# A change to a kernel

A Trainium2 kernel in Tile. Each change is traced through the code before it is run; then its result is given, and at the end why.

## The inputs

From the reference program:

~~~python
D_MODEL = 1024
BATCH = 1
SEQ = 1024
DEPTH = 2
CHUNK = 64
N_MIXERS = 2
MLA_HEADS = 8
MLA_Q_LORA = 512
MLA_KV_LORA = 256
MLA_NOPE = 128
MLA_ROPE = 64
MLA_V = 128
ROPE_THETA = 10000.0
Q_BLOCK = 128
ML_HEADS = 4
ML_DV = D_MODEL // ML_HEADS
ML_DK = ML_DV // 2
D_FF = 2816
CONV_W = 3
EPS = 1e-6
N_MLA_LAYERS = (DEPTH + N_MIXERS - 1) // N_MIXERS
N_ML_LAYERS = DEPTH // N_MIXERS
kernel_name = "hybrid_mla_mlstm_convffn_adaln"
~~~

The reference program's inputs, by name, type and shape:

~~~text
x: float32 [1, 1024, 1024]
c: float32 [1, 1024]
positions: int32 [1, 1024]
mod_w: float32 [2, 1024, 6144]
mod_b: float32 [2, 6144]
mla_w_in: float32 [1, 1024, 832]
mla_q_norm: float32 [1, 512]
mla_w_q_up: float32 [1, 512, 1536]
mla_kv_norm: float32 [1, 256]
mla_w_kv_up: float32 [1, 256, 2048]
mla_w_out: float32 [1, 1024, 1024]
ml_w_in: float32 [1, 1024, 3080]
ml_b_gates: float32 [1, 8]
ml_head_norm: float32 [1, 1024]
ml_w_out: float32 [1, 1024, 1024]
ffn_w_up: float32 [2, 1024, 5632]
ffn_conv_w: float32 [2, 3, 2816]
ffn_conv_b: float32 [2, 2816]
ffn_w_down: float32 [2, 2816, 1024]
final_norm: float32 [1024]
~~~

## The kernel

This version passes the check below. Parts that the changes do not touch are left out, as marked.

~~~python
import math
from contextlib import ExitStack
import numpy as np
import concourse.bass as bass
import concourse.tile as tile
from concourse import mybir
from concourse.masks import make_identity
from concourse._compat import with_exitstack
F32 = mybir.dt.float32
F32R = mybir.dt.float32r
I32 = mybir.dt.int32
AF = mybir.ActivationFunctionType
ALU = mybir.AluOpType
AX = mybir.AxisListType
P = 128
D = 1024
S = 1024
KT = D // P
WIN = 832
HS = 512
# ... lines 21 to 23 left out
FT = 22
# ... lines 25 to 32 left out
DVA = 258
# ... lines 34 to 48 left out
AHEAD, LOOK, RAWS, MRAWS = 4, (7, 5), 5, 2
# ... lines 50 to 81 left out
def trunk_kernel(ctx: ExitStack, tc: tile.TileContext, xT, pos, c_d, cols_d, mod_w, win, winT, w0, w1, wf, wd, out):
# ... lines 83 to 85 left out
    def nm(s):
        n_names[0] += 1
        return f"{s}_{n_names[0]}"
# ... lines 89 to 97 left out
    wst, wp, wbufs, wraws = None, None, 3, 2
    ctx.callback(lambda: wst and wst.close())
    def open_weights(bufs, raws):
        nonlocal wst, wp, wbufs, wraws
        if wst is not None:
            wst.close()
        wst, wp = phase("wp")
        wbufs, wraws = bufs, raws
    def block(i, shape, dt, name):
        return blk.tile(shape, dt, tag=f"b{i}", name=nm(name))
# ... lines 108 to 130 left out
    def unit(src, w=1024):
        raw = wp.tile([P, 1024], F32, tag="wraw", bufs=wraws, name=nm("wraw"))[:, 0:w]
        nc.sync.dma_start(raw, src)
        hi = wp.tile([P, 1024], F32R, tag="whi", bufs=wbufs, name=nm("whi"))[:, 0:w]
        lo = wp.tile([P, 1024], F32R, tag="wlo", bufs=wbufs, name=nm("wlo"))[:, 0:w]
        act.activation(hi, raw, AF.Copy)
        dve.tensor_tensor(lo, raw, hi.bitcast(F32), ALU.subtract)
        return hi, lo
# ... lines 139 to 145 left out
    def turns():
        for e in list(queue):
# ... lines 148 to 161 left out
    def later(n, fn, key):
        queue.append([n, fn, key])
    def need(key):
        while any(e[2] is key for e in queue):
            e = next(e for e in queue if e[2] is key)
            queue.remove(e)
            e[1]()
    def mod_dot(l, i, raw, c=None):
        return dve.scalar_tensor_tensor(raw, raw, 1.0, crow if c is None else c, ALU.mult, ALU.mult, accum_out=modc[l][:, i:i + 1])
    def mod_bias(l, i, n=1):
        mc, b = modc[l][:, i:i + n], COL[f"mb{l}"] + i
        dve.scalar_tensor_tensor(mc, mc, 1.0 if i // 8 in (1, 4) else 0.0, cols_at(b, n), ALU.add, ALU.add)
    def mod_steps(parts, raw_tile, c=None):
        for l, j in parts:
            for k in range(KT):
                raw = raw_tile()
                nc.sync.dma_start(raw, mod_w[l, j * 8 + k])
                yield
                tc.keep_in_program_order(mod_dot(l, j * 8 + k, raw, c))
            mod_bias(l, j * 8, KT)
    class Squares:
# ... lines 183 to 188 left out
        def keep(self, x):
            sq = self.sq()
            act.activation(sq, x, AF.Square)
            self.more.append(sq)
        def add(self, x, **kw):
# ... lines 194 to 197 left out
            else:
# ... lines 199 to 201 left out
                pin(eng.tensor_tensor(self.t, self.t, sq, ALU.add))
    def rstd_cols(ssq, n, ps=None):
# ... lines 204 to 211 left out
        with tc.high_priority():
            dve.tensor_scalar(var[:, 0:nt], st[:, 0:nt], 1.0 / n, EPS, ALU.mult, ALU.add)
# ... lines 214 to 220 left out
    def rstd_later(ssq, n, key, then, wait=None, ps=None, turn=AFTER_RSTD):
        def cols_():
            rstd = rstd_cols(ssq, n, ps)
            later(turn, lambda: then(to_rows(rstd, ssq.w, ps)), key)
        later(wait or AFTER_SSQ, cols_, key)
    def norm_k(p, x, rb, l, j, k, hhi, hlo):
        sh = modc[l][:, j * 8 + k:j * 8 + k + 1]
        sc = modc[l][:, (j + 1) * 8 + k:(j + 1) * 8 + k + 1]
        t = p.tile([P, 1024], F32, tag="raw", bufs=RAWS, name=nm("nt"))[:, 0:HS]
        dve.scalar_tensor_tensor(t, x[:, k, :], sc, rb, ALU.mult, ALU.mult)
        act.activation(hhi[:, k, :], t, AF.Identity, bias=sh)
        dve.scalar_tensor_tensor(hlo[:, k, :], t, sh, hhi[:, k, :].bitcast(F32), ALU.add, ALU.subtract)
# ... lines 233 to 237 left out
    def h_tiles(hf):
        return [block(HB[hf][i], [P, KT, HS], F32R, "h") for i in range(2)]
    def gate_x(x, m, ps, l, j):
        g = modc[l][:, j * 8 + m:j * 8 + m + 1]
        with tc.high_priority():
            dve.scalar_tensor_tensor(x, ps, g, x, ALU.mult, ALU.add)
# ... lines 244 to 254 left out
    xs = [block(0, [P, KT, HS], F32, "x"), None]
    h = [[block(2 + i, [P, KT, HS], F32R, "h") for i in range(2)], None]
    sraw = block(4, [P, 4, D], F32, "sraw")
    wraw = block(5, [P, 4, WIN], F32, "wraw")
# ... lines 259 to 264 left out
    def load_k(k):
# ... lines 266 to 268 left out
        nc.sync.dma_start(wraw[:, k % 4, :], win[k])
        load_x(0, k)
    def prepare(k):
        hi, lo = us[k]
        raw = wraw[:, k % 4, :]
        mod_dot(0, 8 + k, sraw[:, k % 4, :])
        mod_bias(0, 8 + k)
        act.activation(hi[:, 0:WIN], raw, AF.Copy)
        scaled(0, k)
        for o, c0, c1 in ((lo, 0, 768), (hi[:, WIN:896], 768, WIN)):
            dve.tensor_tensor(o, raw[:, c0:c1], hi[:, c0:c1].bitcast(F32), ALU.subtract)
    def scaled(hf, k):
        sc = modc[0][:, 8 + k:9 + k]
        hi, lo = halves(h, hf, k)
        act.activation(hi, xs[hf][:, k, :], AF.Copy, scale=sc)
        dve.scalar_tensor_tensor(lo, xs[hf][:, k, :], sc, hi.bitcast(F32), ALU.mult, ALU.subtract)
# ... lines 285 to 295 left out
    def rope_tables(scr):
# ... lines 297 to 301 left out
        act.activation(ang, pi, AF.Copy, scale=col("invf"))
# ... lines 303 to 306 left out
        act.activation(n1, n1, AF.Copy, scale=2048.0)
        dve.tensor_tensor(n2, n, n1, ALU.subtract)
        for v, part in ((n1, PI1), (n2, PI1), (n1, PI2), (n2, PI2), (n, PI3)):
            dve.scalar_tensor_tensor(ang, v, -part, ang, ALU.mult, ALU.add)
# ... lines 311 to 325 left out
    def x_rows(hf):
        def keep_rb(rb):
            rbs[hf] = p0.tile([P, HS], F32, tag="rbs", bufs=2, name=nm("rbs"))
            act.activation(rbs[hf], rb, AF.Copy)
# ... lines 330 to 335 left out
    cs_d = rope_tables(block(1, [P, 6 * 256], F32, "rt"))
# ... lines 337 to 340 left out
    ssq[0].add(xs[0][:, 0, :])
    rows, shrow, inb = [], None, cst.tile([P, 7], F32, name="inb")
    def load_row():
        r = len(rows)
        if r < KT + 7:
            i = r % 6
            rows.append(tab_tile(i, F32, "row") if i < 4 else p0.tile([P, D], F32, tag=f"row{i}", name=nm("row")))
# ... lines 348 to 355 left out
    def shift_row(i):
# ... lines 357 to 359 left out
        act.activation(shrow[:, i * HS:(i + 1) * HS], ps, AF.Copy)
    def evac(hf, raw, acc, m):
        with tc.high_priority():
            dve.tensor_tensor(raw[:, m, :], acc[m], rbs[hf], ALU.mult)
    for k in range(KT):
        if k < KT - 1:
# ... lines 366 to 370 left out
            elif k == KT - 5:
                xs[1] = block(1, [P, KT, HS], F32, "x")
# ... lines 373 to 376 left out
        else:
            h[1] = [block(4 + i, [P, KT, HS], F32R, "h") for i in range(2)]
            scaled(1, 0)
        if k < KT - 1:
            ssq[0].add(xs[0][:, k + 1, :])
# ... lines 382 to 385 left out
        if k == KT - 1:
            need(ssq[0])
            rawA = block(0, [P, 8, HS], F32, "raw")
        in_k(accA, k, 0, (lambda m: evac(0, rawA, accA, m)) if k == KT - 1 else None)
    def rope_apply(t, rot, hf):
# ... lines 391 to 395 left out
        dve.tensor_tensor(t, t, rot, ALU.add)
# ... lines 397 to 402 left out
    def norm_gain(raw, bias, rb, kt, gain, hi, lo):
        for k in range(kt):
            r, g = raw[:, k, :], col(gain, k)
            dve.scalar_tensor_tensor(r, r, bias[:, k:k + 1], rb, ALU.add, ALU.mult)
            act.activation(hi[:, k, :], r, AF.Copy, scale=g)
            dve.scalar_tensor_tensor(lo[:, k, :], r, g, hi[:, k, :].bitcast(F32), ALU.mult, ALU.subtract)
    cqn = [None, None]
    ckvn = [None]
    def in_norms(hf, raw, ev, ps):
        sq = [Squares(ev, bufs=4), Squares(ev, bufs=4)]
        for m in range(6):
            sq[m // 4].add(raw[:, m, :], bias=inb[:, m:m + 1])
        def rope_key():
            sl = slice(hf * HS, (hf + 1) * HS)
            t, rot = raw[:, 6, :], raw[:, 7, :]
            for a, b in ((0, 64), (64, 0)):
                nc.sync.dma_start(rot[a:a + 64, :], t[b:b + 64, :])
            dve.scalar_tensor_tensor(t, t, inb[:, 6:7], rot, ALU.add, ALU.add)
            rope_apply(t, rot, hf)
            act.activation(kkh[:, sl], t, AF.Copy)
            dve.tensor_tensor(kkl[:, sl], t, kkh[:, sl].bitcast(F32), ALU.subtract)
        if hf == 0:
            rope_key()
        cqn[hf] = block(2 + 2 * hf, [P, 2, 4, HS], F32R, "cqn")
        if hf == 0:
            ckvn[0] = block(3, [P, 2, 2, 2, HS], F32R, "ckvn")
        def gain_q(rb):
            if hf == 1:
                t = p_a[:, 6 * HS:7 * HS]
                act.activation(t, rb, AF.Copy)
                rb = t
            with tc.high_priority():
                norm_gain(raw[:, 0:4], inb[:, 0:4], rb, 4, "qn", cqn[hf][:, 0], cqn[hf][:, 1])
        def gain_kv(rb):
            if hf == 1:
                t = p_a[:, 7 * HS:8 * HS]
                act.activation(t, rb, AF.Copy)
                rb = t
            norm_gain(raw[:, 4:6], inb[:, 4:6], rb, 2, "kvn", ckvn[0][:, hf, 0], ckvn[0][:, hf, 1])
# ... lines 442 to 445 left out
    shrow = block(3, [P, D], F32, "shrow")
    accB = in_acc()
    first = []
    for k in range(KT):
# ... lines 450 to 456 left out
        if k == K_SSQ:
            for i in range(KT):
                ssq[1].add(xs[1][:, i, :])
# ... lines 460 to 473 left out
        if k == KT - 1:
            need(ssq[1])
            rawB = block(1, [P, 8, HS], F32, "raw")
# ... lines 477 to 480 left out
    class Ev:
        def __init__(self):
            self.t, self.n = block(5, [P, 6, HS], F32, "ev"), 0
        def tile(self, *a, **kw):
            self.n += 1
            return self.t[:, self.n - 1, :]
# ... lines 487 to 496 left out
    def split_ps(hi, lo, ps, scale=None):
        if scale is None:
            act.activation(hi, ps, AF.Copy)
            dve.tensor_tensor(lo, ps, hi.bitcast(F32), ALU.subtract)
        else:
            act.activation(hi, ps, AF.Copy, scale=scale)
            dve.scalar_tensor_tensor(lo, ps, scale, hi.bitcast(F32), ALU.mult, ALU.subtract)
# ... lines 504 to 506 left out
    def proj_qr(qr, u, hf):
# ... lines 508 to 512 left out
        act.activation(t, ps, AF.Copy, scale=QSCALE)
        rope_apply(t, rot, hf)
        act.activation(qr[0][0:64, sl], t[0:64, :], AF.Copy)
        act.activation(qr[1][64:128, sl], t[64:128, :], AF.Copy)
        dve.tensor_tensor(qr[0][64:128, sl], t[0:64, :], qr[0][0:64, sl].bitcast(F32), ALU.subtract)
        dve.tensor_tensor(qr[1][0:64, sl], t[64:128, :], qr[1][64:128, sl].bitcast(F32), ALU.subtract)
# ... lines 519 to 539 left out
    p_a = block(0, [P, 8 * HS], F32, "pa")
    qrs = [pa.tile([P, S], F32R, name=f"qr{i}") for i in range(3)]
    def scores(q, kk, qr, hf):
        p = p_a[:, 0:4 * HS].rearrange("p (i s) -> p i s", i=4) if hf == 0 else block(1, [P, 4, S], F32, "p")
        for i in range(4):
# ... lines 545 to 566 left out
            if (hf, i) in SCALE_ACT:
                act.activation(p[:, i, 0:L], p[:, i, 0:L], AF.Copy, scale=rs)
            else:
                dve.tensor_scalar(p[:, i, 0:L], p[:, i, 0:L], rs, None, ALU.mult)
            yield p
    def attend(p, v, i, hf, head):
# ... lines 573 to 587 left out
        yield
        pv = mm_tile("pv")
        for kt in range(nk):
            if kt + TURN < nk:
                ready.append(turn(kt + TURN))
            ph, pl = ready.pop(0)
# ... lines 594 to 596 left out
            yield
        ot = pa.tile([P, HS], F32, tag="ot", bufs=1, name=nm("ot"))
        act.activation(ot, pv, AF.Copy)
        nc.sync.dma_start(o_d[hf][head], ot)
    def split_o(hf, o):
        oh = block(HB[hf][0], [P, KT, HS], F32R, "oh")
        ol = block(HB[hf][1], [P, KT, HS], F32R, "ol")
        yield oh, ol
        for k in range(KT):
            act.activation(oh[:, k, :], o[:, k, :], AF.Copy)
            dve.tensor_tensor(ol[:, k, :], o[:, k, :], oh[:, k, :].bitcast(F32), ALU.subtract)
            yield
    def load_res(hf, xsrc):
        x = block(XB[hf], [P, KT, HS], F32, "x")
# ... lines 611 to 614 left out
    def o_back(hf):
        o = block(XB[hf], [P, KT, HS], F32, "o")
        steps = split_o(hf, o)
        yield next(steps)
        for k in range(NH):
# ... lines 620 to 623 left out
            yield
        if hf == 0:
            for k in range(NH - 2, NH):
                nc.sync.dma_start(o[:, k, :], xT[k, :, 0:HS])
            xs0.append(o)
# ... lines 629 to 640 left out
    def projections():
        for g in range(NH // 2):
            if g % 2 == 0:
                qru = first.pop(0) if first else unit(w0[U_QR + g // 2])
# ... lines 645 to 655 left out
            for i in range(2):
                for hf in range(2):
                    if i == 0:
                        proj_qr(qr, part(qru, g % 2 * 512, 512), hf)
                        yield
                    if (i, hf) not in qs:
                        k_of(i, hf)
                        yield
                        q_of(i, hf)
                    yield qs[i, hf], kks[i], qr[i], kvu, i, hf, g * 2 + i
    def piece(gen, n=1):
        for _ in range(n):
            next(gen, None)
    proj = projections()
    def proj_next():
        for r in proj:
            yield
            if r is not None:
                args.append(r)
# ... lines 675 to 678 left out
    pend = iter(())
    vt = None
    o_first, oA, us = iter(()), [], []
    for n in range(2 * NH):
        q, kk, qr, kvu, i, hf, head = args.pop(0)
        nxt = proj_next()
        sc = scores(q, kk, qr, hf)
        if n == 2 * NH - 1:
            o_first = o_back(0)
            oA.append(next(o_first))
            us = [unit(w0[U_OUT0 + m]) for m in range(3)]
        p = next(sc)
        if n == 0:
            for _ in sc:
                pass
            vt = block(5, [P, 2, 8, 256], F32R, "v")
            proj_v(vt, kvu, 0)
        steps = {"n": lambda: piece(nxt), "p": lambda: piece(pend), "s": lambda: piece(sc),
                 "o": lambda: piece(o_first), "m": lambda: piece(mods, MODS[n])}
# ... lines 698 to 702 left out
        if i == 0 and n > 0:
            if hf == 0:
                vt = block(5, [P, 2, 8, 256], F32R, "v")
# ... lines 706 to 712 left out
    for m in range(EARLY):
        gate_x(oA[1][:, m, :], m, op_mm(oA[0], us.pop(0)), 0, 2)
# ... lines 715 to 727 left out
    def out_proj(px, psC, osrc, us, w, l, early=0):
# ... lines 729 to 733 left out
        for hf in range(2):
            o, x = osrc(hf)
            xs.append(x)
            ssq = Squares(pn)
            for m in range(KT):
                if hf or m >= early:
                    while todo and len(us) < 2:
                        with tc.high_priority():
                            us.append(unit(todo.pop(0)))
                    ps = op_mm(o, us.pop(0))
                    gate_x(x[:, m, :], m, ps, l, 2)
                store_x(2 * l, hf, m, x)
                ssq.keep(x[:, m, :]) if hf and m == KT - 1 else ssq.add(x[:, m, :])
# ... lines 747 to 766 left out
    def split_two(t, k, src):
        act.activation(two(t[0], k), src, AF.Copy)
        dve.tensor_tensor(two(t[1], k), src, two(t[0], k).bitcast(F32), ALU.subtract)
    def split_t(t, j, src, eng):
        act.activation(t[0][:, j, :], src, AF.Copy)
        eng.tensor_tensor(t[1][:, j, :], src, t[0][:, j, :].bitcast(F32), ALU.subtract)
# ... lines 773 to 778 left out
    def operands_second(px, xs, rb, l, T, j=3, kept=None, t4_home=0):
        x1, x2 = xs
        for k in range(0, KT, 2):
            by_rows(x2, k, rb)
            for i in (k, k + 1):
                h_of(x2, i, l, x2[:, i, :], j)
                if kept and i < 4:
                    nc.sync.dma_start(kept[i], x2[:, i, :])
        low = (0, 2)
        for k in low:
            dve.tensor_tensor(two(x1, k), two(x2, k), two(x1, k), ALU.subtract)
            split_two(T["T1"], k, two(x1, k))
        for k in low:
            split_two(T["B22"], k, two(x2, k + 4))
        def rest():
            yield
            for k in low:
                dve.tensor_tensor(two(x1, k), two(x2, k + 4), two(x1, k), ALU.subtract)
                split_two(T["T2"], k, two(x1, k))
            yield
            for k in low:
                dve.tensor_tensor(two(x2, k), two(x2, k + 4), two(x2, k), ALU.subtract)
                split_two(T["T3"], k, two(x2, k))
            yield
            t4 = home(px, t4_home, F32R, "T4")
            T["T4"] = t4[:, 0:4], t4[:, 4:8]
            for k in low:
                dve.tensor_tensor(two(x1, k), two(x1, k + 4), two(x1, k), ALU.subtract)
                split_two(T["T4"], k, two(x1, k))
        T["rest"] = rest()
        next(T["rest"])
    def home(px, i, dt, name):
        return (px if i > 5 else blk).tile([P, KT, HS], dt, tag=f"b{i}", name=nm(name))
    def mlp(px, psC, T, l, u_d, pd, done, cols, extra=None, scaled=None, store=None, more=None, spill=None, homes=(6, 0), first=None):
        cw = lambda m, j: col(f"cw{l}", m * 3 + j)
        stF, pf = phase("pf", side="right")
        pF[:] = [pf]
        def raw(m, i):
            t = px.tile([P, 1024], F32, tag="raw", bufs=RAWS, name=nm("raw"))
            nc.sync.dma_start(t, wf[l, m, i])
            return t
        room = []
        def wop(src, eng):
            if not room:
                t = [wp.tile([P, 1024], F32R, tag=f"w{j}", bufs=wbufs, name=nm(f"w{j}")) for j in ("hi", "lo")]
                room.extend([x[:, i * HS:(i + 1) * HS] for x in t] for i in range(2))
            hi, lo = [v[:, 0:src.shape[-1]] for v in room.pop(0)]
# ... lines 826 to 838 stand in the diff
            def w_s4(g):
                if g["again"]:
                    g["ra"] = raw(g["m"], 0)
                dve.tensor_tensor(g["s"], g["s"], g["ra"][:, 0:HS], ALU.subtract)
                dve.tensor_tensor(g["t"], g["ra"][:, HS:], g["s"], ALU.subtract)
                return wop(g["t"], dve)
            def w_s3(g):
                dve.tensor_tensor(g["t"], g["ra"][:, 0:HS], g["rg"][:, 0:HS], ALU.subtract)
                return wop(g["t"], dve)
            def w_g2(g):
                if "rg" not in g:
                    g["rg"] = raw(g["m"], 1)
                return wop(g["rg"][:, HS:], dve)
            return {1: w_a, 2: lambda g: wop(g["ra"][:, HS:], dve), 3: w_s4, 4: w_g2,
                    5: w_s1, 6: lambda g: wop(g["s"], dve), 7: w_s3}
        def prod(ps, w, t, first, T=T):
            need(T["B11" if t in ("B11", "B21") else "T1"])
            for j in range(4):
                mm3(ps, wk(w, j), (T[t][0][:, j, :], T[t][1][:, j, :]), first and j == 0, j == 3, not first)
        def bank(name):
            return psC.tile([P, HS], F32, tag="up", bufs=4, name=nm(name))
        def half_a(g):
            return pf.tile([P, HS + 2], F32, tag="a", bufs=5, name=nm("a"))
        def conv(g, a):
            t = pf.tile([P, HS], F32, tag="ct", bufs=4, name=nm("ct"))
            m = g["m"]
            act.activation(t, a[:, 2:], AF.Identity, bias=col(f"cb{l}", m), scale=cw(m, 2))
            dve.scalar_tensor_tensor(t, a[:, 1:HS + 1], cw(m, 1), t, ALU.mult, ALU.add)
            dve.scalar_tensor_tensor(t, a[:, 0:HS], cw(m, 0), t, ALU.mult, ALU.add)
            act.activation(t, t, AF.Gelu)
            return t
        def out(g, hf, t, gate):
            dve.tensor_tensor(t, t, gate, ALU.mult)
            nc.sync.dma_start(u_d[g["m"]][hf], t)
        def p1(g, w):
            g["A"] = mm_tile("pa")
            prod(g["A"], w, "B11", True)
            a = g["a1"] = half_a(g)
            pool.memset(a[:, 0:2], 0.0)
            with tc.high_priority():
                act.activation(a[:, 2:], g["A"], AF.Copy)
        def p2(g, w):
            b = bank("pb")
            prod(b, w, "B21", True)
            with tc.high_priority():
                dve.tensor_tensor(g["a1"][:, 2:], g["a1"][:, 2:], b, ALU.add)
        def p5(g, w):
            g["D"] = bank("pd")
            prod(g["D"], w, "T1", True)
            g["g2"] = pf.tile([P, HS], F32, tag="g2", bufs=2, name=nm("g2"))
            with tc.high_priority():
                act.activation(g["g2"], g["D"], AF.Copy)
        def p3(g, w):
            prod(g["D"], w, "B22", False)
            a = g["a2"] = half_a(g)
            dve.tensor_copy(a[:, 0:2], g["a1"][:, HS:HS + 2])
            with tc.high_priority():
                act.activation(a[:, 2:], g["D"], AF.Copy)
        def p6(g, w):
            prod(g["A"], w, "T2", False)
            with tc.high_priority():
                dve.tensor_tensor(g["a2"][:, 2:], g["a2"][:, 2:], g["A"], ALU.add)
            g["t1"] = conv(g, g.pop("a1"))
            g["t2"] = conv(g, g.pop("a2"))
        def p7(g, w):
            prod(g["A"], w, "T3", False)
            with tc.high_priority():
                dve.tensor_tensor(g["g2"], g["g2"], g["A"], ALU.add)
            out(g, 1, g["t2"], g["g2"])
        def p4(g, w):
            prod(g["A"], w, "T4", False)
            with tc.high_priority():
                out(g, 0, g["t1"], g["A"])
        def sequence(groups, made, run):
            seq = [(k, g) for g in groups[:AHEAD] for k in (1, 2)]
            a, b = groups[0:2], groups[2:4]
            for k, pair in ((5, a), (3, a), (6, a), (7, a), ((5, 4), b), (3, b), (6, b), (7, b), (4, b)):
                seq += [(k, g) for g in pair] if k != (5, 4) else [(5, b[0]), (5, b[1]), (4, a[0]), (4, a[1])]
            for n in range(AHEAD, len(groups)):
                prev = (lambda k: [(k, groups[n - 1])]) if n > AHEAD else lambda k: []
                g = groups[n]
                seq += [(5, g), (1, g), *prev(7), (2, g), *prev(4), (3, g), (6, g)]
            seq += [(k, groups[-1]) for k in (7, 4)]
            return [(lambda k=k, g=g: made[k](g), lambda w, k=k, g=g: run[k](g, w)) for k, g in seq]
        seq = sequence([{"m": m, "again": m < AHEAD} for m in range(FT)], weights_of(raw),
# ... lines 924 to 935 stand in the diff
            hooks.setdefault(i, []).append(fn)
        order = [(g, op) for g in range(len(DG)) for op in ORD[g]]
        Q, ops, xs, W = {}, {}, [None, None], {}
        where = {"q11": ("A", 0, 1), "q21": ("A", 1, 1), "q12": ("B", 0, 0), "q22": ("B", 1, 0)}
        def q(g, name):
            k0, n = DG[g]
            t, i, hf = where[name]
            if (g, t) not in Q:
                Q[g, t] = home(px, 2 if t == "A" else homes[0], F32, "q")
            v = Q[g, t][:, 4 * i:4 * i + n]
            if (g, name) not in Q:
                Q[g, name] = v
                for j in range(n):
                    nc.sync.dma_start(v[:, j, :], u_d[k0 + i * n + j][hf])
            return v
        def operand(i):
            g, op = order[i]
            n = DG[g][1]
            t = blk.tile([P, KT, HS], F32R, tag=f"b{SLOT[i % 4]}", name=nm("U"))
            ops[i] = t[:, 0:4], t[:, 4:8]
            src, a, b = {"B11": ("q11", None, None), "B21": ("q21", None, None), "B22": ("q22", None, None),
                         "T1": ("q11", "q12", "q11"), "T2": ("q11", "q22", "q11"), "T3": ("q12", "q22", "q12"),
                         "T4": ("q21", "q21", "q11")}[op]
            src, a, b = [v and q(g, v) for v in (src, a, b)]
            for k0, k1 in ((0, 2), (2, n)):
                w = src[:, k0:k1, :]
                hi, lo = [v[:, k0:k1, :] for v in ops[i]]
                if a is not None:
                    dve.tensor_tensor(w, a[:, k0:k1, :], b[:, k0:k1, :], ALU.subtract)
                act.activation(hi, w, AF.Copy)
                dve.tensor_tensor(lo, w, hi.bitcast(F32), ALU.subtract)
                yield
        def whole_operand(i):
            for _ in operand(i):
                pass
        def block_of(g, p, b):
            k0, n = DG[g]
            if (g, p, b) not in W:
                t = (pd[0] if b > 1 else px).tile([P, 1024], F32, tag="raw1" if b > 1 else "raw",
                                                  bufs=4 if b > 1 else RAWS, name=nm("raw"))
                c0 = (k0 + b % 2 * n) * P
                v = t[:, 0:2 * n * P]
                nc.sync.dma_start(v.rearrange("q (p c) -> q p c", p=2),
                                  wd[l, p + b // 2 * 4:p + b // 2 * 4 + 2, :, c0:c0 + n * P].rearrange("p q c -> q p c"))
                W[g, p, b] = v
            return W[g, p, b]
        def two_sum(g, p):
            W[g, p, "s"] = wp.tile([P, 1024], F32, tag="wraw", bufs=wraws, name=nm("wsum"))[:, 0:2 * DG[g][1] * P]
            dve.tensor_tensor(W[g, p, "s"], block_of(g, p, 2), block_of(g, p, 3), ALU.add)
            return W[g, p, "s"]
        def derive(g, p):
            if (g, p, "d") not in W:
                W[g, p, "d"] = True
                sm, a11, a12, a21 = W[g, p, "s"], *[block_of(g, p, b) for b in range(3)]
                dve.tensor_tensor(sm, sm, a11, ALU.subtract)
                dve.tensor_tensor(a11, a11, a21, ALU.subtract)
                dve.tensor_tensor(a21, a12, sm, ALU.subtract)
        def d_two(g, p, op):
            if op in ("B11", "B21"):
                src, eng = block_of(g, p, int(op == "B21")), dve
            elif op == "T1":
                src, eng = two_sum(g, p), dve
            elif op == "T4":
                src, eng = block_of(g, p, 3), dve
            else:
                derive(g, p)
                src = {"B22": block_of(g, p, 2), "T2": W[g, p, "s"], "T3": block_of(g, p, 0)}[op]
                eng = dve
            n = src.shape[-1]
            hi, lo = [wp.tile([P, 1024], F32R, tag=f"w{j}", bufs=wbufs, name=nm(f"w{j}"))[:, 0:n] for j in ("hi", "lo")]
            act.activation(hi, src, AF.Copy)
            eng.tensor_tensor(lo, src, hi.bitcast(F32), ALU.subtract)
            for i in range(2):
                W[g, p + i, op] = [x[:, i * n // 2:(i + 1) * n // 2] for x in (hi, lo)]
# ... lines 1010 to 1014 left out
        def d_run(i, p, w, t0=0, width=HS):
# ... lines 1016 to 1029 left out
            if g == len(DG) - 1 and op in ("B22", "T3", "B21", "T4"):
                for c0, cw_ in ((0, HS),) if hf == 0 else cols:
                    if t0 <= c0 < t0 + width:
# ... lines 1033 to 1035 left out
                        with tc.high_priority():
                            if op == "T4" and (p == 3 or p == 2 and c0 > 0):
                                stats[hf, c0].keep(xs[hf][:, m, c0:c0 + cw_])
                            else:
                                stats[hf, c0].add(xs[hf][:, m, c0:c0 + cw_])
                        if store is not None:
                            store(hf, m, xs[hf])
                        if scaled is not None:
                            scaled(xs[hf][:, m, c0:c0 + cw_], m)
            if g == len(DG) - 1 and p == 3 and op in ("T3", "T4"):
                done(hf, t0, width, xs[hf], stats[hf, t0])
        def load_x_tiles(hf):
            xs[hf] = home(px, 7 if hf else homes[1], F32, "x")
            for m in range(KT):
                nc.sync.dma_start(xs[hf][:, m, :], x_d[2 * l][hf][m])
        def turn():
            stF.close()
            st, p = phase("pd", side="right")
            pd.extend((p, st))
        for i in REST:
            hook(i, lambda: (need(T["T1"]), piece(T["rest"])))
        hook(ends[5], lambda: whole_operand(0))
        hook(ends[2], lambda: whole_operand(1))
        hook(ends[3], lambda: (q(0, "q12"), q(0, "q22")))
        hook(ends[7], lambda: load_x_tiles(1))
        hook(ends[4] + 2, turn)
        hook(ends[4] + 2, lambda: load_x_tiles(0))
        for i, (g, op) in enumerate(order):
            parts = cols if i == len(order) - 1 else ((0, HS),)
            gen = []
            for t0, width in parts:
                for p in range(4):
                    if i == 0 and p in (0, 2):
                        hook(len(seq) - 1, lambda p=p: whole_operand(2 + p // 2))
                    if p == 0 and t0 == 0 and 0 < i and i + 3 < len(order):
                        hook(len(seq) - 1, lambda i=i, gen=gen: gen.append(operand(i + 3)))
                    if p in (0, 2) and t0 == 0 and 0 < i and i + 3 < len(order):
                        hook(len(seq) - 1, lambda gen=gen, p=p: piece(gen[0], 1 + p))
                    make = lambda g=g, p=p, op=op: d_w(g, p, op)
                    seq.append((make, lambda w, i=i, p=p, t0=t0, width=width: d_run(i, p, w, t0, width)))
        e = ends[4]
        seq[e:e + 3] = [*seq[e + 1:e + 3], seq[e]]
        base = len(seq)
        if more is not None:
            seq += more(weights_of, prod, bank, sequence, lambda i, fn: hook(base + i, fn))
        ws = []
        for i, (_, run_) in enumerate(seq):
            while len(ws) < len(seq) and len(ws) <= i + LOOK[(i - base if i >= base else i) >= 2 * AHEAD]:
                ws.append(seq[len(ws)][0]())
# ... lines 1085 to 1110 stand in the diff
        nc.sync.dma_start(t, wf[1, m, i])
        return t
    def ff_store(k, m, hl):
        i = FIRST.index((k, m))
        for d, v in zip(ff_d[i // 2], hl):
# ... lines 1116 to 1123 stand in the diff
        if i % 2 == 0:
            w = [wp.tile([P, 1024], F32R, tag=f"w{j}", bufs=wbufs, name=nm(f"w{j}")) for j in ("hi", "lo")]
            for v, d in zip(w, ff_d[i // 2]):
                nc.gpsimd.dma_start(v, d.bitcast(F32R))
            for j in range(2):
                ff_w[i + j] = [v[:, j * HS:(j + 1) * HS] for v in w]
        return ff_w[i]
    pF = []
    ORD = (("B11", "B21", "T1", "B22", "T2", "T3", "T4"),) * 2 + (("B11", "T1", "T2", "B22", "T3", "B21", "T4"),)
    x_d = [[[dram.tile([P, HS], F32, name=f"xd{i}_{hf}_{m}") for m in range(KT)] for hf in range(2)] for i in range(3)]
    u_d = [[[dram.tile([P, HS], F32, name=f"ud{l}_{m}_{hf}") for hf in range(2)] for m in range(FT)] for l in range(2)]
    SEVEN = {1: "B11", 2: "B21", 5: "T1", 6: "T2", 3: "B22", 7: "T3", 4: "T4"}
    wo_d = [{(op, p): [dram.tile([P, 1024], F32, name=f"wo{l}{op}{p}{j}") for j in "hl"]
             for op in SEVEN.values() for p in (0, 2)} for l in range(2)]
    def spill_units(l, w, u0):
        def load(t, m, i):
            nc.sync.dma_start(t, w[u0 + m + 4 * i])
            return t
        def store(k, m, hl):
            for d, v in zip(wo_d[l][SEVEN[k], m // 2 * 2], hl):
                nc.sync.dma_start(d[:, m % 2 * HS:(m % 2 + 1) * HS], v.bitcast(F32))
        return load, store
    class OutProj:
        ORDER = "B11", "T1", "T2", "B22", "T3", "B21", "T4"
        HOME = {"B11": 3, "T1": 4, "T2": 1, "B22": 7, "T3": 3, "B21": 7, "T4": 1}
        def __init__(self, l, o):
            self.l, self.o, self.ops, self.w = l, o, {}, {}
            self.a, self.d = {}, {}
        def load(self, op, p):
            w = [wp.tile([P, 1024], F32R, tag=f"w{j}", bufs=wbufs, name=nm(f"w{j}")) for j in ("hi", "lo")]
            for v, d in zip(w, wo_d[self.l][op, p]):
                nc.gpsimd.dma_start(v, d.bitcast(F32R))
            for i in range(2):
                self.w[op, p + i] = [v[:, i * HS:(i + 1) * HS] for v in w]
        def ahead(self, op, p, n=2):
            todo = [(o, q) for o in self.ORDER for q in (0, 2)]
            i = todo.index((op, p // 2 * 2)) + n
            if p % 2 == 0 and i < len(todo):
                self.load(*todo[i])
        def operand(self, px, op):
            q = {"q12": self.o[0][:, 0:4], "q22": self.o[0][:, 4:8], "q11": self.o[1][:, 0:4], "q21": self.o[1][:, 4:8]}
            src, a, b = {"B11": ("q11", None, None), "B21": ("q21", None, None), "B22": ("q22", None, None),
                         "T1": ("q11", "q12", "q11"), "T2": ("q11", "q22", "q11"), "T3": ("q12", "q22", "q12"),
                         "T4": ("q21", "q21", "q11")}[op]
            t = home(px, self.HOME[op], F32R, "U")
            self.ops[op] = t[:, 0:4], t[:, 4:8]
            for k in (0, 2):
                w = two(q[src], k)
                if a is not None:
                    dve.tensor_tensor(w, two(q[a], k), two(q[b], k), ALU.subtract)
# ... lines 1174 to 1184 left out
        def add(self, xs, op, p, ps):
# ... lines 1186 to 1190 left out
    def out_seven(job, px, psC, xs, l):
# ... lines 1192 to 1195 left out
        for p in range(4):
            job.add(xs, "B11", p, job.a[p])
        for op in job.ORDER[1:]:
            if op != "T1":
                job.operand(px, op)
            for p in range(4):
                job.ahead(op, p)
                done = job.add(xs, op, p, job.product(op, p, up_ps))
                if done:
# ... lines 1205 to 1207 left out
                    (ssq[hf].keep if hf and m == KT - 1 else ssq[hf].add)(xs[hf][:, m, :])
# ... lines 1209 to 1213 left out
        for n, i in (("T1", 1), ("B22", 0), ("T2", 5), ("T3", 7)):
            t = home(px, i, F32R, n)
# ... lines 1216 to 1247 left out
    def og_form(o):
        act.activation(o, o, AF.Tanh, scale=0.5)
        pool.tensor_scalar(o, o, 0.5, 0.5, ALU.mult, ALU.add)
    def mixer_products(weights_of, prod, bank, sequence, hook):
        def unit_raw(m, i):
            t = px.tile([P, 1024], F32, tag="raw", bufs=RAWS, name=nm("raw"))
# ... lines 1254 to 1266 left out
        def p1(g, w):
            g["A"] = mm_tile("ma")
            prod(g["A"], w, "B11", True, hT)
            g["a1"] = held("raw1", [P, 1024], 4)
            with tc.high_priority():
                act.activation(g["a1"], g["A"], AF.Copy)
        def p2(g, w):
            b = bank("mb")
            prod(b, w, "B21", True, hT)
            with tc.high_priority():
                dve.tensor_tensor(g["a1"], g["a1"], b, ALU.add)
            result(g, 0, 0, g.pop("a1"))
        def p5(g, w):
            g["D"] = bank("md")
            prod(g["D"], w, "T1", True, hT)
            g["g2"] = held("g2", [P, HS], 2)
            with tc.high_priority():
                act.activation(g["g2"], g["D"], AF.Copy, scale=scale_of(g))
        def p3(g, w):
            prod(g["D"], w, "B22", False, hT)
            g["a2"] = held("raw1", [P, 1024], 4)
            with tc.high_priority():
                act.activation(g["a2"], g["D"], AF.Copy)
        def p6(g, w):
            prod(g["A"], w, "T2", False, hT)
            with tc.high_priority():
                dve.tensor_tensor(g["a2"], g["a2"], g["A"], ALU.add)
            result(g, 0, 1, g.pop("a2"))
        def p7(g, w):
            prod(g["A"], w, "T3", False, hT)
            with tc.high_priority():
                dve.scalar_tensor_tensor(g["g2"], g["A"], scale_of(g), g["g2"], ALU.mult, ALU.add)
            result(g, 1, 1, g.pop("g2"))
        def p4(g, w):
            prod(g["A"], w, "T4", False, hT)
            t = held("raw1", [P, 1024], 4)
            with tc.high_priority():
                act.activation(t, g["A"], AF.Copy, scale=scale_of(g))
            result(g, 1, 0, t)
        def b12():
            t = block(1, [P, KT, HS], F32R, "B12")
            hT["B12"] = t[:, 0:4], t[:, 4:8]
            for k in (0, 2):
                r = px.tile([P, 1024], F32, tag="raw", bufs=RAWS, name=nm("raw")).rearrange("p (k t) -> p k t", k=2)
# ... lines 1311 to 1314 left out
        def v_first(j, w):
            if j == 0:
                need(hT["B11"])
                vps.extend(mm_tile("vf") for _ in range(4))
# ... lines 1319 to 1322 left out
            if j == 2:
                v = pD[0].tile([P, 1024], F32, tag="raw1", bufs=4, name=nm("v"))
                with tc.high_priority():
                    for t in range(4):
                        act.activation(v[:, t * 256:(t + 1) * 256], vps[t][:, 0:256], AF.Copy)
# ... lines 1328 to 1330 left out
        for i in REST:
            hook(i + 3, lambda: (need(hT["T1"]), piece(hT["rest"])))
        hook(n * 7 - 2, b12)
        seq = [(lambda j=j: unit(w1[U_MV0[j]]), lambda w, j=j: v_first(j, w)) for j in range(3)]
        seq += sequence([{"m": m, "again": m < AHEAD} for m in range(n)], weights_of(unit_raw),
                        {1: p1, 2: p2, 3: p3, 4: p4, 5: p5, 6: p6, 7: p7})
        return seq
    pD = []
    mlp(px, psC, T, 0, u_d[0], pD, done, ((0, HS),), lambda i: piece(mods, i >= DOTS and i % 4 == 0),
        store=lambda hf, m, x: store_x(1, hf, m, x), more=mixer_products, spill=up_spill())
# ... lines 1341 to 1353 left out
    ys = [block(i, [P, KT, HS], F32, "y") for i in (5, 0)]
    def qk_load(hd):
        r = []
        for i, t in enumerate(("qT", "kT")):
            r.append([pm.tile([P, HS], F32, tag=f"{t}{hf}", name=nm(t)) for hf in range(2)])
# ... lines 1359 to 1365 left out
    R = MH * NC
# ... lines 1367 to 1370 left out
    def va_tiles():
        hi, lo = [pm.tile([P, 8, w], F32R, tag=f"va{w}", name=nm("va")) for w in (DVA, 256)]
        pool.memset(hi[:, :, 256:DVA].bitcast(F32), 1.0)
        return hi, lo
    def v_proj(hd):
        va = va_tiles()
        uv = [unit(w1[U_MV + 2 * hd + i]) for i in range(2)]
        yield va
        for t2 in range(4):
# ... lines 1380 to 1388 left out
            yield va
    def ogates():
        u = unit(w1[U_MO + OG])
        yield
        for m in range(OG, KT):
            if m > OG:
                u = unit(w1[U_MO + m])
            for hf in range(2):
                ps = mm_tile("inp")
                for k in range(KT):
                    mm3(ps, wk(u, k), hk(hf, k), k == 0, k == KT - 1)
                    if k == KT - 1:
                        act.activation(ys[hf][:, m, :], ps, AF.Copy)
                        og_form(ys[hf][:, m, :])
                    yield
    def pair(tag):
        return [pm.tile([P, HS], F32R, tag=f"{tag}{j}", bufs=2, name=nm(tag)) for j in "hl"]
    def split(t, tag):
        hi, lo = pair(tag)
        act.activation(hi, t, AF.Copy)
        dve.tensor_tensor(lo, t, hi.bitcast(F32), ALU.subtract)
        return hi, lo
    grows = []
    def load_rows(hd, hf):
# ... lines 1413 to 1416 left out
        grows.append((e, ib))
    def prep(hd, qT, kT, res):
        for hf in range(2):
            q, k = qT[hf], kT[hf]
            e, ib = grows.pop(0)
            for c in range(4):
                cs = slice(c * P, (c + 1) * P)
                dve.tensor_scalar(e[:, cs], e[:, cs], gcl(GA, hd, hf * 4 + c), 0.0, ALU.subtract, ALU.max)
# ... lines 1425 to 1442 left out
            res.append((pT, qw, kw))
            if hd < MH - 1:
                load_rows(hd + 1, hf)
            yield
    def chain(hd, pre, va, res):
# ... lines 1448 to 1452 left out
        def state(cc):
# ... lines 1454 to 1456 left out
            hi, lo = [pm.tile([P, DVA], F32R, tag=f"C{j}", bufs=3, name=nm("C")) for j in "hl"]
            with tc.high_priority():
                if cc == 0:
                    dve.tensor_copy(Cn, pc)
                else:
                    dve.scalar_tensor_tensor(Cn, Cs[cc - 1][0], gcl(GDEC, hd, cc), pc, ALU.mult, ALU.add)
                act.activation(hi, Cn, AF.Copy)
                dve.tensor_tensor(lo, Cn, hi.bitcast(F32), ALU.subtract)
            Cs[cc] = Cn, (hi, lo)
        state(0)
        state(1)
        for hf in range(2):
            ob = pm.tile([P, 4, DVA], F32, tag="ob", bufs=2, name=nm("ob"))
            ss = pm.tile([P, 4], F32, tag="ss", bufs=2, name=nm("ss"))
            for c in range(4):
# ... lines 1472 to 1478 left out
                act.activation(ob[:, c, :], po, AF.Copy)
                act.activation(po[:, 0:256], po[:, 0:256], AF.Square, scale=1.0 / 16.0, accum_out=ss[:, c:c + 1])
                yield
# ... lines 1482 to 1490 left out
            dve.tensor_scalar(d, d, EPS, None, ALU.add)
# ... lines 1492 to 1496 left out
            res.append(ob)
# ... lines 1498 to 1520 left out
    v0 = wp.tile([P, 1024], F32, tag="wraw", bufs=wraws, name=nm("v0"))
# ... lines 1522 to 1530 left out
    g1, g2 = crow[0:R, 0:4 * P], crow[0:R, 4 * P:8 * P]
    gi, gf, gb, gc = [g1[:, i * P:(i + 1) * P] for i in range(4)]
    ga, gu, gw, gl = [g2[:, i * P:(i + 1) * P] for i in range(4)]
# ... lines 1534 to 1543 left out
    def gates0():
# ... lines 1545 to 1551 left out
        dve.tensor_scalar(gw, gu, 1.0, None, ALU.add)
        act.activation(gl, gw, AF.Ln)
        dve.tensor_scalar(ga, gw, -1.0, None, ALU.add)
        dve.tensor_tensor(gu, gu, ga, ALU.subtract)
        dve.reciprocal(gw, gw)
        dve.tensor_tensor(gu, gu, gw, ALU.mult)
        dve.tensor_tensor(gl, gl, gu, ALU.add)
        dve.tensor_scalar(gf, gf, 0.0, None, ALU.min)
        dve.tensor_tensor(gf, gf, gl, ALU.subtract)
        pool.memset(one, 1.0)
        dve.tensor_tensor_scan(gb, one, gf, 0.0, ALU.mult, ALU.add)
        dve.tensor_tensor(ga, gi, gb, ALU.subtract)
        dve.tensor_tensor_scan(gc, ga, ga, NEG, ALU.max, ALU.max)
    def gates1():
# ... lines 1566 to 1569 left out
        for i in range(MH):
            sl = slice(i * NC, (i + 1) * NC)
            dve.tensor_tensor_scan(mend[:, sl], grow[:, sl], grow[:, R + i * NC:R + (i + 1) * NC], 0.0,
                                   ALU.max, ALU.add)
# ... lines 1574 to 1576 left out
    def gates2():
# ... lines 1578 to 1587 left out
        dve.tensor_tensor(gb, gb, gM, ALU.add)
# ... lines 1589 to 1599 left out
    piece(og, GATES[3] + 1)
# ... lines 1601 to 1605 left out
    vs, ends = None, lambda: None
    for hd in range(MH):
# ... lines 1608 to 1610 left out
        ends()
        if hd > 0:
            va = next(vs)
            piece(mods, 3)
        else:
            piece(og, 31 - GATES[3])
        run(steps)
        if hd > 0:
            piece(vs)
            piece(mods, 3)
            run(vs)
            piece(mods, 2)
        if hd < MH - 1:
            qk = qk_load(hd + 1)
        for _ in chain(hd, pre, va, obs):
            piece(og, 2)
        ends = lambda hd=hd, obs=obs: finish(hd, obs, 1)
        if hd < MH - 1:
            vs = v_proj(hd + 1)
            piece(vs, 2)
# ... lines 1631 to 1634 left out
    job.load("B11", 0)
    job.load("B11", 2)
# ... lines 1637 to 1639 left out
    ends()
# ... lines 1641 to 1645 left out
    xs = [home(px, i, F32, "x") for i in (2, 6)]
# ... lines 1647 to 1653 left out
    def gain(x, m):
        act.activation(x, x, AF.Copy, scale=col("fn", m))
# ... lines 1656 to 1666 left out
    mlp(px, psC, T, 1, u_d[1], pD, done, ((0, 256), (256, 256)), lambda i: piece(mods, i >= 60 and i % 6 == 0), gain,
# ... lines 1668 to 1677 left out
def arrange(inputs):
    a = {k: np.asarray(v) for k, v in inputs.items()}
# ... lines 1680 to 1685 left out
    for l in range(2):
        put(f"mb{l}", _cols(a["mod_b"][l]))
        cw = a["ffn_conv_w"][l]
        put(f"cw{l}", cw.reshape(3, FT, P).transpose(2, 1, 0).reshape(P, FT * 3))
# ... lines 1690 to 1727 left out
    wf = np.empty((2, FT, 2, P, 1024), f)
    wd = np.empty((2, KT, P, FT * P), f)
    for l in range(2):
        up = _units(a["ffn_w_up"][l])
        wf[l, :, 0] = up[:FT]
        wf[l, :, 1] = up[FT:]
# ... lines 1734 to 1737 left out
def kernel(**inputs):
# ... lines 1739 to 1742 left out
    for name, a in arrange(inputs):
        arrays[f"in_{name}"] = a
        args.append(nc.dram_tensor(f"in_{name}", a.shape, mybir.dt.from_np(a.dtype), kind="ExternalInput").ap())
    args.append(nc.dram_tensor("out_0", (KT, P, S), F32, kind="ExternalOutput").ap())
# ... lines 1747 to 1750 left out
~~~

## The check

Each version is built for the chip and then run in the instruction-level simulator with its race detector on. The run must end, and the outputs must be finite and agree with the reference within bounds. A version can fail by a data race, a semaphore race, a deadlock, NaN or inf, wrong values, a read of memory that it has not written, or a refusal by the build. The simulator fills memory that was never written with NaN and refuses most reads of bytes that still belong to an earlier tile. Tile gives a tile its slot at its first write; tiles of one tag take their slots in the order in which the code first writes them, while other ready work may be reordered; a deadlock over slots is found when the kernel is built.

## Change 1, to the kernel above

~~~diff
--- before.py
+++ after.py
@@ -826,13 +826,13 @@
             act.activation(hi, src, AF.Copy)
             eng.tensor_tensor(lo, src, hi.bitcast(F32), ALU.subtract)
             return hi, lo
-        def weights_of(raw, room_for=None):
+        def weights_of(raw):
             def w_a(g):
                 g["ra"] = raw(g["m"], 0)
                 return wop(g["ra"][:, 0:HS], dve)
             def w_s1(g):
                 g["rg"] = raw(g["m"], 1)
-                t = room_for() if room_for else wp.tile([P, 1024], F32, tag="wraw", bufs=wraws, name=nm("wsum"))
+                t = wp.tile([P, 1024], F32, tag="wraw", bufs=wraws, name=nm("wsum"))
                 g["s"], g["t"] = t[:, 0:HS], t[:, HS:]
                 dve.tensor_tensor(g["s"], g["rg"][:, 0:HS], g["rg"][:, HS:], ALU.add)
                 return wop(g["s"], dve)
@@ -924,12 +924,7 @@
                        {1: p1, 2: p2, 3: p3, 4: p4, 5: p5, 6: p6, 7: p7})
         if first is not None:
             seq[:len(FIRST)] = [(lambda i=i: first(i), seq[i][1]) for i in range(len(FIRST))]
-        if spill is not None:
-            items = list(spilled(weights_of, spill[:2], 2, spill[2]))
-            for n in range(SPILL[2]):
-                m = len(items) // SPILL[2]
-                at = SPILL[0] + n * (SPILL[1] + m)
-                seq[at:at] = items[n * m:n * m + m]
+        spills = spilled(*spill) if spill is not None else iter(())
         ends = {k: len(seq) - 1 - i for i, k in enumerate((4, 7, 6, 3, 0, 2, 0, 1, 5))}
         hooks = {}
         def hook(i, fn):
@@ -1085,26 +1080,39 @@
             run_(ws[i])
             for fn in hooks.get(i, ()):
                 fn()
-            if extra is not None and i < ends[4] + 1:
+            if i < ends[4] - 1 and i >= SPILL[0] and i % 5 in SPILL[1]:
+                piece(spills)
+            if extra is not None and i < FT * 7:
                 extra(i)
     SLOT = (1, 4, 3, 5)
     DG = ((0, 4), (8, 4), (16, 3))
     REST = (7, 8, 10)
     DOTS = 28
-    SPILL = (40, 10, 11)
+    SPILL = (30, (1, 3))
     FIRST = [(k, m) for m in range(4) for k in (1, 2)] + [(k, m) for k in (5, 3, 6, 7) for m in range(2)]
-    def spilled(weights_of, spill, home, items):
-        rooms, groups = [], {}
-        def room_for():
-            if not rooms:
-                t = block(home, [P, 4, 1024], F32, "sp")
-                rooms.extend([t[:, i, :] for i in range(4)])
-            rooms.append(rooms.pop(0))
-            return rooms[-1]
-        made = weights_of(lambda m, i: spill[0](room_for(), m, i), room_for)
-        for k, m in items:
-            g = groups.setdefault(m, {"m": m, "again": False})
-            yield (lambda k=k, g=g: made[k](g)), (lambda w, k=k, m=m: spill[1](k, m, w))
+    def spilled(load, store, items):
+        room = block(2, [P, 4, 1024], F32, "sp")
+        ra, rg = room[:, 0, :], room[:, 1, :]
+        a1, a2, g1, g2 = [v[:, j * HS:(j + 1) * HS] for v in (ra, rg) for j in range(2)]
+        sums = {7: (a1, a1, g1, ALU.subtract), 5: (g1, g1, g2, ALU.add), 6: (g1, g2, a1, ALU.subtract),
+                3: (a2, a2, g1, ALU.subtract)}
+        n = 0
+        for m, keys in items:
+            load(ra, m, 0)
+            if 7 in keys:
+                load(rg, m, 1)
+            yield
+            for k in keys:
+                src = {1: a1, 2: a2, 4: g2}.get(k)
+                if src is None:
+                    src, u, v, op = sums[k]
+                    dve.tensor_tensor(src, u, v, op)
+                n += 1
+                hi, lo = [room[:, 2 + n % 2, j * HS:(j + 1) * HS].bitcast(F32R) for j in range(2)]
+                act.activation(hi, src, AF.Copy)
+                dve.tensor_tensor(lo, src, hi.bitcast(F32), ALU.subtract)
+                store(k, m, (hi, lo))
+                yield
     ff_d = [[dram.tile([P, 1024], F32, name=f"ff{i}{j}") for j in "hl"] for i in range(len(FIRST) // 2)]
     ff_w = {}
     def ff_load(t, m, i):
@@ -1116,8 +1124,8 @@
             nc.sync.dma_start(d[:, i % 2 * HS:(i % 2 + 1) * HS], v.bitcast(F32))
     def up_spill():
         load, store = spill_units(1, w1, U_OUT1)
-        ff = sorted(FIRST, key=lambda x: (x[1], (1, 2, 5, 3, 6, 7).index(x[0])))
-        items = [(k, m) for m in range(4) for k in (1, 2, 5, 3, 6, 7, 4)] + [(k, m + 4) for k, m in ff]
+        items = [(m, (1, 7, 5, 4, 6, 2, 3)) for m in range(4)]
+        items += [(m + 4, (1, 7, 5, 6, 2, 3) if m < 2 else (1, 2)) for m in range(4)]
         return (lambda t, m, i: load(t, m, i) if m < 4 else ff_load(t, m - 4, i),
                 lambda k, m, w: store(k, m, w) if m < 4 else ff_store(k, m - 4, w), items)
     def ff_first(i):
~~~

### Trace

1. The hunks, in order.
 - `weights_of(raw)` loses `room_for`; the sum tile in `w_s1` is always a `wp` tile of tag `wraw`.
 - In `mlp`, the insertion of spill items into `seq` goes; `spills = spilled(*spill)` is made instead, a lazy generator.
 - In the run loop, `piece(spills)` is called when `i < ends[4] - 1 and i >= SPILL[0] and i % 5 in SPILL[1]`; the bound on `extra` becomes `i < FT * 7`.
 - `SPILL` becomes `(30, (1, 3))`. `spilled` is rewritten around one tile `room` of tag `b2`, [P, 4, 1024] F32 (rows 0 and 1 raw, rows 2 and 3 hi/lo results).
 - `up_spill` gives items as `(m, keys)` in a new key order.

2. `weights_of`. The one remaining visible caller inside `mlp` passes `weights_of(raw)`, and `mixer_products` calls `weights_of(unit_raw)`. Neither passes a second argument. The old caller that did was `spilled`, which is rewritten. This closes.

3. Algebra. Is each key still the same matrix? The old code gives 1: a1, 2: a2, 5: g1+g2, 3: a2-(g1+g2-a1), 6: g1+g2-a1, 7: a1-g1, 4: g2. The new order is 1, 7, 5, 4, 6, 2, 3.
 - Key 1 reads a1. Key 7 makes a1 := a1-g1. Key 5 makes g1 := g1+g2. Key 4 reads g2.
 - Key 6 makes g1 := g2-(a1-g1), which is g1+g2-a1 in the original names.
 - Key 2 reads a2, and key 3 makes a2 := a2-g1, as before.
 Groups without key 4 keep the order. Groups with keys (1, 2) load only `ra` and never touch `rg`. The `sums` entries close.

4. Operands. `hi` and `lo` are halves of row 2 or 3 viewed as F32R; ACT writes `hi`, DVE reads `hi.bitcast(F32)` and writes `lo`, all in SBUF, all 4-byte. Row 2+n%2 is rewritten two keys later, and that write is a tracked access to the same tile as the earlier store DMA, so Tile orders it. The next `load(ra, ...)` is likewise ordered after the readers of `ra`. Partition counts are 128 throughout. No illegal operand appears.

5. Space. `room` is 4*1024*4 = 16384 bytes per partition, as was the old `sp` block with the same tag `b2`; a [P, KT, HS] F32 block is 8*512*4 = 16384 too. No growth.

6. Length of `seq`. The first 8 entries are keys 1 and 2 for four groups; then come 8 for pair a, 4 for the `(5, 4)` step and 8 for pair b: 28. Group 4 adds 5, groups 5 to 21 add 7 each (119), and the tail adds 2: 28+5+119+2 = 154 = 22*7. Nothing is inserted any more. So `ends[4]` = 153, `ends[7]` = 152, `ends[6]` = 151, `ends[3]` = 150, `ends[2]` = 148, `ends[1]` = 146, `ends[5]` = 145.

7. Number of turns given to the generator. The condition needs 30 <= i < 152 and i%5 in {1, 3}. First turns: 31, 33, 36, 38. Each block of five gives two. From 30 to 149 there are 24 blocks, 48 turns; then 151 (151%5 = 1) gives one, and 153 is excluded by `i < ends[4] - 1`. The total is 49. Each `piece(spills)` is a single `next`.

8. Number of turns needed. `spilled` yields once after the loads of an item and once after each key.
 - m = 0..3: 4*(1+7) = 32.
 - m = 4, 5: 2*(1+6) = 14, running total 46.
 - m = 6, 7: 2*(1+2) = 6, total 52.
 Stores cover 28+12+4 = 44 keys, equal to the old 28 plus len(FIRST) = 16, so the items themselves are complete. But 52 turns are needed and 49 are given. Turn 47 (i=146) loads m=6, turn 48 (i=148) stores key 1, turn 49 (i=151) stores key 2. Item m=7 needs turns 50, 51 and 52, which never come.

9. Is there a drain elsewhere that finishes the generator? `spills` is a name made by this diff inside `mlp`; its uses are the assignment and `piece(spills)`. Lines left out are unchanged by the diff and so hold no use of the new name; nothing drains it. The two stores `ff_store(1, 3, ...)` and `ff_store(2, 3, ...)` are never traced.

10. Who reads those bytes? `FIRST` begins (1,0), (2,0), (1,1), (2,1), (1,2), (2,2), (1,3), (2,3), so the missing keys are indices 6 and 7, both halves of `ff_d[3]`, hi and lo. In `ff_first`, `if i % 2 == 0:` at i=6 does `nc.gpsimd.dma_start(v, d.bitcast(F32R))` for `ff_d[3]`. `mlp` calls `first(i)` for i in range(16) when `first` is given; the layer 1 call's last arguments are left out, but `ff_first` exists for that parameter. The old code inserted all 44 items in `seq`, every one of which ran. So two DRAM tiles, `ff30h`/`ff31`-style pairs by name, correct form `ff3h` and `ff3l`, are read without any write to them.

11. Tag `b2` at the end. Hook `ends[5]` = 145 runs `whole_operand(0)`, which makes `Q[0, "A"]` with `home(px, 2, ...)`, tag `b2`. Turns before that: 30..144 is 23 blocks, 46 turns, exactly through m=5. Turns 47 to 49 touch `room` after the code has written Q. Does that lock up? Q's first load must wait for the release of `room`, which depends on all its accessors, the late ones included. Those late loads, copies and stores depend on `wf`, `room` and DRAM only, not on Q, and ready work may be reordered ahead of the blocked load. The entries 146 to 152 of `seq` do not read Q either. No cycle follows from the printed lines, though this is a fragile place.

12. `extra`. The old `seq` had 154+44 = 198 entries, so multiples of four from 28 to 196 gave 43 mod pieces; now 28 to 152 give 32. Whether the modulation generator is still finished in time depends on its parts and on lines left out. Later `piece(mods, ...)` calls advance other generators. This stays undecided and is not needed for the verdict.

13. Weighing. The shortfall of three turns (49 against 52) is certain on every schedule: group 3's first two weight operands of layer 1 are never spilled and then are loaded from DRAM that nothing wrote. The simulator holds NaN there, so the load is a read of unwritten memory, and NaN in the products would only be its consequence. The `b2` overlap could at most give a build deadlock and is less sure. The forecast is a failure by reading memory that was never written.

Verdict before the run: it reads memory that it has not written, or goes out of bounds (chance of passing: 4 in 100).

### Result

The version produced NaN or inf.

~~~text
NonfiniteError: ff3h_4265 has 131072 nan elements, 100%
~~~

## Trying a fix

Steps 8 to 10 found this: 49 turns are given where `spilled` needs 52, so item m=7 is never stored. `ff3h` is the first tile of `ff_d[3]`, FIRST indices 6 and 7; 131072 = 128*1024 elements, 100%, means both halves are unwritten.

~~~diff
--- before.py
+++ after.py
@@ -1089,5 +1089,5 @@
     REST = (7, 8, 10)
     DOTS = 28
-    SPILL = (30, (1, 3))
+    SPILL = (30, (1, 3, 4))
     FIRST = [(k, m) for m in range(4) for k in (1, 2)] + [(k, m) for k in (5, 3, 6, 7) for m in range(2)]
     def spilled(load, store, items):
~~~

Three turns per five entries give 51 in 30 to 114, and i=116 gives the 52nd, so every item is stored, before hook 145 writes the next `b2` tile in program order. The start, and so the wait for the earlier holder of `b2`, stays. No space is added; tracked accesses order the denser row reuse. The 32 calls of `extra`, against 43 before, could still hide an unfinished modulation, whose remaining steps rest on lines left out. Chance of passing: 82 in 100.

The patched version passed the check.

The run confirms that enough turns cure the fault (not run on a chip). The forecast's "32 calls of `extra`, against 43 before" is inexact: `extra` is called at each of 154 indices, and 32 of those calls do a `next` on `mods`. The spill work now ends at i = 116, so its spread to 151 is given up. Nothing drains `spills`, so a longer item list could fall short again; finishing it before hook 145 would mend that.

## Why change 1 failed

The deciding rule comes from the code: a generator runs only as many segments as it is advanced. Before the change the 44 spill items stood in `seq`, whose entries all run, so no count of turns could leave one out. A chip would also be harmed, since layer 1 would multiply by whatever bytes that DRAM held (not run).

The trace in hindsight. Steps 7 and 8 decided it: 49 turns against 52 recount correctly. Step 13 ranked the unwritten read first with NaN as its consequence, while the check reported the NaN itself; the cause is the same. The doubt in step 11 over tag `b2` was no deadlock: the failing version built with its turns at 146, 148 and 151, and in the patched version the spill work ends before `whole_operand(0)` at 145. Step 12's doubt also closes in the simulator, as the `extra` bound is unchanged in the passing version. Step 10 rested partly on the left-out layer 1 call; the message agrees with it.

To carry over. When work moves from a list that runs in full to a generator advanced under a condition on the loop index, count the advances within the bounds, with any later drain, against the generator's yields, and trace any shortfall to the reader of the unwritten items.
